# A change to a kernel

A Trainium2 kernel in raw Bass. Each change is traced through the code before it is run; then its result is given, and at the end why.

## The inputs

From the reference program:

~~~python
D_MODEL = 1024
BATCH = 1
SEQ = 1024
DEPTH = 1
N_MIXERS = 3
NORM_EPS = 1e-6
POOL_WINDOWS = (2, 4, 8, 16)
POOL_GROUPS = len(POOL_WINDOWS)
POOL_CH = D_MODEL // POOL_GROUPS
SCONV_WIDTH = 3
SSM_EXPAND = 2
SSM_D_INNER = SSM_EXPAND * D_MODEL
SSM_HEAD_DIM = 64
SSM_HEADS = SSM_D_INNER // SSM_HEAD_DIM
SSM_GROUPS = 4
SSM_STATE = 128
SSM_CONV_WIDTH = 4
SSM_CHUNK = 128
SSM_CONV_DIM = SSM_D_INNER + 2 * SSM_GROUPS * SSM_STATE
SSM_IN_DIM = SSM_D_INNER + SSM_CONV_DIM + SSM_HEADS
MOE_GROUPS = 4
MOE_EXPERTS_PER_GROUP = 8
MOE_EXPERTS = MOE_GROUPS * MOE_EXPERTS_PER_GROUP
MOE_TOP_K = 2
MOE_D_FF = 512
MOE_BLOCK = 128
N_POOL_LAYERS = len(range(0, DEPTH, N_MIXERS))
N_SCONV_LAYERS = len(range(1, DEPTH, N_MIXERS))
N_SSM_LAYERS = len(range(2, DEPTH, N_MIXERS))
kernel_name = "hybrid_pool_conv_ssd_hmoe"
_drawn_inputs = setup_inputs
def setup_inputs(seed: int = 0) -> dict:
    key = jax.random.key(seed)
    ks = jax.random.split(key, 24)
    f32 = jnp.float32
    d = D_MODEL
    def nrm(k, shape, fan_in):
        return jax.random.normal(k, shape, f32) * (fan_in ** -0.5)
    def gain(k, shape):
        return 1.0 + 0.05 * jax.random.normal(k, shape, f32)
    dt0 = jnp.exp(jax.random.uniform(ks[13], (N_SSM_LAYERS, SSM_HEADS), f32)
                  * (np.log(0.1) - np.log(0.001)) + np.log(0.001))
    dt_bias = dt0 + jnp.log(-jnp.expm1(-dt0))
    a_log = jnp.log(jax.random.uniform(ks[14], (N_SSM_LAYERS, SSM_HEADS), f32, 1.0, 16.0))
    return {
        "x": jax.random.normal(ks[0], (BATCH, SEQ, d), f32),
        "norm_mix": gain(ks[1], (DEPTH, d)),
        "norm_ffn": gain(ks[2], (DEPTH, d)),
        "norm_final": gain(ks[3], (d,)),
        "pool_w": nrm(ks[4], (N_POOL_LAYERS, POOL_GROUPS, POOL_CH, POOL_CH), POOL_CH),
        "pool_scale": gain(ks[5], (N_POOL_LAYERS, d)),
        "sconv_in_w": nrm(ks[6], (N_SCONV_LAYERS, d, 3 * d), d),
        "sconv_taps": nrm(ks[7], (N_SCONV_LAYERS, SCONV_WIDTH, d), SCONV_WIDTH),
        "sconv_out_w": nrm(ks[8], (N_SCONV_LAYERS, d, d), d),
        "ssm_in_w": nrm(ks[9], (N_SSM_LAYERS, d, SSM_IN_DIM), d),
        "ssm_conv_w": nrm(ks[10], (N_SSM_LAYERS, SSM_CONV_WIDTH, SSM_CONV_DIM), SSM_CONV_WIDTH),
        "ssm_conv_b": 0.01 * jax.random.normal(ks[11], (N_SSM_LAYERS, SSM_CONV_DIM), f32),
        "ssm_dt_bias": dt_bias,
        "ssm_a_log": a_log,
        "ssm_d": gain(ks[12], (N_SSM_LAYERS, SSM_HEADS)),
        "ssm_norm_w": gain(ks[15], (N_SSM_LAYERS, SSM_D_INNER)),
        "ssm_out_w": nrm(ks[16], (N_SSM_LAYERS, SSM_D_INNER, d), SSM_D_INNER),
        "router_group_w": nrm(ks[17], (DEPTH, d, MOE_GROUPS), d),
        "router_group_b": 0.01 * jax.random.normal(ks[18], (DEPTH, MOE_GROUPS), f32),
        "router_expert_w": nrm(ks[19], (DEPTH, d, MOE_EXPERTS), d),
        "router_expert_b": 0.01 * jax.random.normal(ks[20], (DEPTH, MOE_EXPERTS), f32),
        "expert_w_gu": nrm(ks[21], (DEPTH, MOE_EXPERTS, d, 2 * MOE_D_FF), d),
        "expert_w_down": nrm(ks[22], (DEPTH, MOE_EXPERTS, MOE_D_FF, d), MOE_D_FF),
    }
def setup_inputs(seed=0):
    import zlib
    import numpy as np
    out = dict(_drawn_inputs(seed))
    spreads = {}
    factors = {'router_group_b': 3.305, 'router_expert_b': 4.576}
    for name, (base, spread) in spreads.items():
        noise = np.random.default_rng([zlib.crc32(name.encode()), seed]).standard_normal(out[name].shape)
        drawn = base * np.exp(spread * noise) if base else spread * noise
        out[name] = __import__('jax').numpy.asarray(drawn.astype(out[name].dtype))
    for name, factor in factors.items():
        out[name] = (out[name] * factor).astype(out[name].dtype)
    return out
~~~

## The kernel

This version passes the check below. Parts that the changes do not touch are left out, as marked.

~~~python
from contextlib import ExitStack
import numpy as np
import concourse.bass as bass
from concourse import mybir
def hybrid_pool_moe(nc, x, norm_mix, norm_ffn, norm_final, pool_w, pool_scale,
                    w_rg, b_rg, w_re, b_re, w_gu, w_down, out):
    f32, f32r, bf16 = mybir.dt.float32, mybir.dt.float32r, mybir.dt.bfloat16
    i32, u32 = mybir.dt.int32, mybir.dt.uint32
    ALU, ACT, AX = mybir.AluOpType, mybir.ActivationFunctionType, mybir.AxisListType.X
    P = 128
    TOKENS, D = x.shape[1], x.shape[2]
    TILES = TOKENS // P
# ... lines 13 to 15 left out
    NG = w_rg.shape[2]
    E = w_re.shape[2]
    NJ = E // NG
    NL = NG + E
    K = 2
    F = w_down.shape[2]
    KD, KF = D // P, F // P
    N = 512
    OVERFLOW = K * TOKENS // P - 1
    BLOCKS = E + OVERFLOW + 1
    FAR = 100000.0
# ... lines 27 to 39 stand in the diff
            return ctx.enter_context(nc.semaphore(name))
        KB = 1024
        ARENA = 204 * KB
        base = (nc.sbuf_base + 31) // 32 * 32
        ctx.enter_context(nc.sbuf_tensor("arena", [P, ARENA // 4], f32))
        def at(name, shape, dt, offset):
            return nc.alloc_sbuf_tensor_at(name, shape, dt, offset=base + offset)
# ... lines 47 to 57 stand in the diff
        hid = at("hid", [P, KF, P], f32, WORK + 18 * KB)
        h_hi = at("h_hi", [P, KF, P], f32r, WORK + 20 * KB)
        h_lo = at("h_lo", [P, KF, P], f32r, WORK + 22 * KB)
        ysb = at("ysb", [P, D], f32, WORK + 24 * KB)
# ... lines 62 to 76 left out
        iota_p = at("iota_p", [P, P], bf16, WORK + 20 * KB)
        iota_b = at("iota_b", [P, BLOCKS], f32, WORK + 20 * KB + 256)
        tile_no = at("tile_no", [P, K * TILES], f32, WORK + 20 * KB + 448)
        part_no = at("part_no", [P, 1], f32, WORK + 20 * KB + 512)
# ... lines 81 to 87 stand in the diff
        band_w = at("band_w", [P, NG, P], f32, RW + 20 * KB)
        halo_w = at("halo_w", [P, NG, HALO], f32, RW + 22 * KB)
        tri_f = at("tri_f", [P, P], f32, RW + 22 * KB + 256)
        nm_rows = at("nm_rows", [KD, P], f32, RW + 22 * KB + 768)
# ... lines 92 to 94 left out
        def room(first, last):
            cursor[0], cursor[1] = first, last
        def tmp(name, shape, dt=f32):
            size = int(np.prod(shape)) * (2 if dt == bf16 else 4)
            here = cursor[0]
            cursor[0] += (size + 31) // 32 * 32
            assert cursor[0] <= cursor[1], name
            return at(name, [P] + list(shape), dt, here)
        KT = K * TILES
# ... lines 104 to 114 stand in the diff
        t64 = [tmp(f"t64_{n}", [TILES, NJ]) for n in range(5)]
        t8 = [tmp(f"t8_{n}", [TILES]) for n in range(8)]
        room(WORK + 20 * KB + 576, WORK + 22 * KB)
        chosen = tmp("chosen", [TILES + 1, E], bf16)
        PAD = E // 2
        run = [tmp(f"run{n}", [PAD + E]) for n in range(2)]
# ... lines 121 to 127 stand in the diff
        k16 = [small(f"k16_{n}", [P, KT], f32) for n in range(4)]
        k16i = [small(f"k16i_{n}", [P, KT], i32) for n in range(2)]
        row16 = small("row16", [P, KT], bf16)
        slot = [small(f"slot{n}", [P, BLOCKS], f32) for n in range(2)]
        ident = small("ident", [P, P], f32)
        logit = small("logit", [P, TILES, NL], f32)
        bias = small("bias", [P, NL], f32)
        ss = small("ss", [P, TILES], f32)
        rs = small("rs", [P, TILES], f32)
        ss2 = small("ss2", [P, TILES], f32)
        rs2 = small("rs2", [P, TILES], f32)
        count0 = small("count0", [P, NG], f32)
        ncount0 = small("ncount0", [P, NG], f32)
# ... lines 141 to 150 stand in the diff
        psum = ctx.enter_context(nc.psum_tensor("psum", [P, 8, N], f32))
        bank = lambda b, n=1: psum[:, b:b + n, :].rearrange("p b n -> p (b n)")
        PT, PY, NXT, LG, MISC, SLOTS = bank(0, 2), bank(2, 2), bank(4, 2), bank(6), bank(7), bank(6)
        GU, Y, XT, HT = bank(0, 2), bank(2, 2), bank(4, 2), bank(6)
# ... lines 155 to 161 left out
        dve_step = sem("dve_step")
# ... lines 163 to 167 left out
        squares = sem("squares")
# ... lines 169 to 175 left out
        res_made = sem("res_made")
        squares2 = sem("squares2")
        nx_made = sem("nx_made")
# ... lines 179 to 185 left out
        e_shift = sem("e_shift")
        e_exp = sem("e_exp")
# ... lines 188 to 204 stand in the diff
        x_split = sem("x_split")
        silu_done = sem("silu_done")
# ... lines 207 to 209 left out
        h_split = sem("h_split")
        y_copied = sem("y_copied")
# ... lines 212 to 221 stand in the diff
        MAIN = E * PER_STEP
        def pair(s, j):
            if isinstance(s, int) and s == 0:
                return j
            if isinstance(s, int) and s == E:
                return PER_STEP * E - (PER_STEP - GU_PAIRS) + (j - GU_PAIRS)
            return s * PER_STEP + (j - (PER_STEP - GU_PAIRS))
        def slot_of(s0, j, ring):
# ... lines 230 to 243 stand in the diff
                with eng.Fori(0, n) as v:
                    body(v)
            return n
        @block.sync
        def _(sp):
            def load_x(i):
                sp.dma_start(res[:, i, :], x_rows[i * P:(i + 1) * P, :]).then_inc(x_in[i], 16)
            load_x(0)
            sp.dma_start(nm_rows[:], norm_mix.rearrange("a (j p) -> (a j) p", p=P)).then_inc(nm_in, 16)
            load_x(1)
            sp.dma_start(pw_in[:], pool_w[0].rearrange("g (j p) d -> p (g j) d", p=P)).then_inc(mix_w_in, 16)
            sp.dma_start(sc_all[:], pool_scale.to_broadcast([P, D])).then_inc(mix_w_in, 16)
            load_x(2)
            sp.dma_start(nf_all[:], norm_ffn.to_broadcast([P, D])).then_inc(nf_in, 16)
            sp.dma_start(wr_g[:], w_rg[0].rearrange("(p k) e -> p (k e)", k=KD)).then_inc(router_w_in, 16)
# ... lines 259 to 264 stand in the diff
                q = slot_of(s0, j, RAW)
                src = gu_rows if j < GU_PAIRS else dn_rows
# ... lines 267 to 276 stand in the diff
            main_steps(sp, step)
            sp.wait_ge(over_made, 1)
            n = sp.value_load(n_over[0:1, 0:1], min_val=0, max_val=OVERFLOW)
            with sp.If(n):
                with sp.Fori(0, n) as v:
                    e = sp.value_load(over_e[0:1, bass.ds(v, 1)], min_val=0, max_val=E - 1)
                    for j in range(PER_STEP):
                        sp.wait_ge(lo_done, v * PER_STEP + (MAIN - PER_STEP + j + 1))
                        src = gu_rows if j < GU_PAIRS else dn_rows
# ... lines 286 to 300 stand in the diff
            chain = [0]
            def link(ins):
                chain[0] += 1
                ins.then_inc(consts, 1)
                pool.wait_ge(consts, chain[0])
# ... lines 306 to 312 left out
            nc.gpsimd.affine_select(out=ident[:], in_=ident[:], compare_op=ALU.not_equal, fill=1.0,
                                    base=0, pattern=[[-1, P]], channel_multiplier=1)
            link(nc.gpsimd.affine_select(out=band_w[:], in_=band_w[:], compare_op=ALU.is_ge, fill=0.0,
                                         base=0, pattern=[[0, NG], [1, P]], channel_multiplier=-1))
            for g, w in enumerate(WINDOWS):
                last = nc.gpsimd.affine_select(out=band_w[:, g, :], in_=band_w[:, g, :],
# ... lines 319 to 321 left out
            for g, w in enumerate(WINDOWS):
                nc.gpsimd.affine_select(out=halo_w[:, g, :], in_=halo_w[:, g, :], compare_op=ALU.is_ge,
                                        fill=0.0, base=w - 1 - P, pattern=[[-1, HALO]],
                                        channel_multiplier=1)
            nc.gpsimd.affine_select(out=tri_f[:], in_=tri_f[:], compare_op=ALU.is_gt, fill=0.0,
                                    base=0, pattern=[[1, P]], channel_multiplier=-1)
            nc.gpsimd.iota(iota_p[:], [[1, P]], base=0, channel_multiplier=0,
# ... lines 329 to 335 stand in the diff
            nc.gpsimd.iota(steps7[:], [[P, OVERFLOW // 2]], base=P, channel_multiplier=0,
                           allow_small_or_imprecise_dtypes=True)
# ... lines 338 to 341 left out
            def store(i):
                pool.wait_ge(nx_made, i + 1)
# ... lines 344 to 347 left out
            for par in range(2):
                pool.wait_ge(nx_stored[par], 16 * (TILES // 2))
# ... lines 350 to 420 stand in the diff
                    act.wait_ge(pooled, i - XS + 2)
                nc.scalar.activation(xs_hi[:, i % XS, :], res[:, i, :], ACT.Identity,
                                     scale=rs[:, i:i + 1]).then_inc(xs_hi_done, 1)
            def split_pooled(i):
                act.wait_ge(pooled, i + 1)
                if i >= 1:
                    act.wait_ge(mixed, i)
                nc.scalar.activation(pt_hi[:].rearrange("p k t -> p (k t)"), PT, ACT.Copy)\
# ... lines 429 to 435 stand in the diff
                    act.wait_ge(logits_done, i - 1)
                nc.scalar.activation(nxT[:, i % 2, :, :].rearrange("p k t -> p (k t)"), NXT, ACT.Copy)\
# ... lines 438 to 443 left out
            nc.scalar.activation(pw_hi[:], pw[:], ACT.Copy).then_inc(pw_hi_done, 1)
# ... lines 445 to 457 left out
            def router_exps():
# ... lines 459 to 461 left out
                nc.scalar.activation(t8[3][:], t8[2][:], ACT.Exp).then_inc(e_exp, 1)
            def split_pair(s, s0, j, use):
                q = slot_of(s0, j, RAW)
                act.wait_ge(raw_in[q], use)
                if not (isinstance(s, int) and pair(s, j) < SPLIT):
# ... lines 467 to 476 stand in the diff
                    .then_inc(x_hi_done, 1)
            def silu_block(s, gu_end):
                act.wait_ge(pair_used, gu_end)
                if not (isinstance(s, int) and s == 0):
                    act.wait_ge(hid_made, s)
                nc.scalar.activation(silu[:], GU[:, 0:F], ACT.Silu).then_inc(silu_done, 1)
            def split_h_block(s, dn_end):
# ... lines 484 to 486 left out
                nc.scalar.activation(h_hi[:].rearrange("p k t -> p (k t)"), HT, ACT.Copy)\
                    .then_inc(h_hi_done, 1)
            def copy_y(s, dn_end):
# ... lines 490 to 502 stand in the diff
                        if s0 < E:
                            split_x_block(s)
                    if s0 == 0 and j == SPLIT:
# ... lines 506 to 512 stand in the diff
            copy_y(E - 1, MAIN)
            act.wait_ge(over_made, 1)
            n = act.value_load(n_over[0:1, 0:1], min_val=0, max_val=OVERFLOW)
            with act.If(n):
# ... lines 517 to 523 stand in the diff
                    split_x_block(v + E)
                    for j in range(GU_PAIRS):
                        over_pair(j)
                    silu_block(v + E, first + GU_PAIRS)
                    split_h_block(v + E, first)
# ... lines 529 to 545 stand in the diff
            def link(ins):
                chain[0] += 1
                ins.then_inc(dve_step, 1)
                dve.wait_ge(dve_step, chain[0])
            V = nc.vector
            def scale_x(i):
                dve.wait_ge(squares, i + 1)
                V.reciprocal(rs[:, i:i + 1], rs[:, i:i + 1]).then_inc(scales, 1)
# ... lines 554 to 559 left out
            for g, w in enumerate(WINDOWS):
                last = V.tensor_scalar(count0[:, g:g + 1], count0[:, g:g + 1], float(w), None, ALU.min)
# ... lines 562 to 579 left out
            last.then_inc(pw_made, 1)
# ... lines 581 to 591 left out
            V.tensor_tensor(pw_lo[:], pw[:], pw_hi[:].bitcast(f32), ALU.subtract).then_inc(pw_split, 1)
# ... lines 593 to 598 left out
            def add_mixed(i):
# ... lines 600 to 607 left out
                last.then_inc(res_made, 1)
            def norm_2(m):
                dve.wait_ge(squares2, m + 1)
# ... lines 611 to 614 left out
                V.scalar_tensor_tensor(nx[:, m % 2, :, :].rearrange("t k p -> t p k"),
# ... lines 616 to 618 left out
                                       ALU.mult, ALU.mult).then_inc(nx_made, 1)
# ... lines 620 to 636 left out
            def low_first(j):
                dve.wait_ge(hi_done, j + 1)
                V.tensor_tensor(w_lo[:, j, :], raw[:, j, :], w_hi[:, j, :].bitcast(f32),
                                ALU.subtract).then_inc(lo_done, 1)
            def bc(ap, axis, shape):
                return ap.unsqueeze(axis).to_broadcast(shape)
# ... lines 643 to 690 left out
            ends = a[:, PAD:]
# ... lines 692 to 697 left out
            V.tensor_copy(k16[1][:], k16i[0][:])
            link(V.tensor_tensor(prod[:], pick[:], e32[1][:].unsqueeze(1).unsqueeze(1).to_broadcast(SK),
                                 ALU.mult))
            link(V.tensor_reduce(by_k(k16[2][:]), prod[:], AX, ALU.add))
# ... lines 702 to 735 stand in the diff
                q = slot_of(s0, j, SPLIT)
                V.tensor_tensor(w_lo[:, q, :], raw[:, slot_of(s0, j, RAW), :],
                                w_hi[:, q, :].bitcast(f32), ALU.subtract).then_inc(lo_done, 1)
# ... lines 739 to 751 left out
            def low_h(s):
                dve.wait_ge(h_hi_done, s + 1)
# ... lines 754 to 760 stand in the diff
                        hidden(s - 1)
                        if s0 < E:
# ... lines 763 to 768 stand in the diff
                        low_pair(s, s0, j)
            main_steps(dve, step)
            dve.wait_ge(over_made, 1)
            n = dve.value_load(n_over[0:1, 0:1], min_val=0, max_val=OVERFLOW)
            with dve.If(n):
                with dve.Fori(0, n) as v:
                    def over_pair(j):
                        dve.wait_ge(hi_done, v * PER_STEP + (MAIN + j + 1))
                        V.tensor_tensor(w_lo[:, j % SPLIT, :], raw[:, j, :],
                                        w_hi[:, j % SPLIT, :].bitcast(f32), ALU.subtract)\
                            .then_inc(lo_done, 1)
# ... lines 780 to 782 left out
                    hidden(v + E)
# ... lines 784 to 802 stand in the diff
            pe.wait_ge(consts, 2)
            pe.wait_ge(nm_in, 16)
            nc.tensor.transpose(MISC[:, 0:KD], nm_rows[:], ident[0:KD, 0:KD]).then_inc(nm_turned, 1)
            def pool_tile(i):
# ... lines 807 to 811 left out
                for c in range(KD):
# ... lines 813 to 816 left out
                    for n, (xs, par, mask, c0, width) in enumerate(terms):
                        last = mm(PT[:, c0:c0 + width], xs[:, par, cols], mask,
                                  start=(n == 0), stop=(n == len(terms) - 1))
                last.then_inc(pooled, 1)
            def mix_tile(i):
# ... lines 822 to 824 left out
                if i >= 1:
                    pe.wait_ge(res_made, i)
# ... lines 827 to 832 left out
                last.then_inc(mixed, 1)
            def turn_tile(i):
                pe.wait_ge(nx_made, i + 1)
# ... lines 836 to 839 left out
                last.then_inc(nx_turned, 1)
            def logits_tile(i):
# ... lines 842 to 847 left out
                last.then_inc(logits_done, 1)
# ... lines 849 to 862 left out
            for i in range(TILES):
                last = mm(MISC[:, (i + 1) * E:(TILES + 1) * E].rearrange("p (i e) -> p i e", e=E), ones[:],
                          chosen[:, i:i + 1, :].to_broadcast([P, TILES - i, E]),
                          start=False, stop=(i == TILES - 1))
            last.then_inc(ranked, 1)
            pe.wait_ge(rows_made, 1)
            for n in range(KT):
                for hot in (part_of, tile_of):
                    last = mm(SLOTS[:, 0:BLOCKS], is_row[:, n, :], hot[:, n, :],
                              start=(n == 0 and hot is part_of), stop=(n == KT - 1 and hot is tile_of))
            last.then_inc(slotted, 1)
            def products(dst, hi, lo, j0, chunks, slot, cols=1024):
                for c in range(2):
                    ch = j0 + c
                    for a, b in ((hi, w_hi), (hi, w_lo), (lo, w_hi)):
                        for n in range(2):
                            last = mm(dst[:, n * N:(n + 1) * N], a[:, ch, :],
                                      b[:, slot, c * D + n * N:c * D + (n + 1) * N],
# ... lines 881 to 893 stand in the diff
                if not (isinstance(s, int) and s == 0):
                    pe.wait_ge(h_split, s)
                for c in range(KF):
                    last = nc.tensor.transpose(HT[:, c * P:(c + 1) * P], hid[:, c, :], ident[:])
                last.then_inc(hid_turned, 1)
            def gu_pair(s, j, q, slot):
# ... lines 900 to 903 left out
                pe.wait_ge(lo_done, q + 1)
                products(GU, x_hi, x_lo, 2 * j, KD, slot).then_inc(pair_used, 1)
            def dn_pair(s, j, q, slot):
                if j == 0:
                    pe.wait_ge(h_split, s + 1)
                    if not (isinstance(s, int) and s == 0):
                        pe.wait_ge(y_copied, s)
# ... lines 911 to 926 stand in the diff
                    turn_h(s)
            main_steps(pe, step)
            pe.wait_ge(over_made, 1)
# ... lines 930 to 936 stand in the diff
                    for j in range(GU_PAIRS, PER_STEP):
                        dn_pair(v + E, j - GU_PAIRS, v * PER_STEP + (MAIN + j), j % SPLIT)
_INS = ["x", "norm_mix", "norm_ffn", "norm_final", "pool_w", "pool_scale", "router_group_w",
# ... lines 940 to 953 left out
~~~

## The check

Each version is built for the chip and then run in the instruction-level simulator with its race detector on. The run must end, and the outputs must be finite and agree with the reference within bounds. A version can fail by a data race, a semaphore race, a deadlock, NaN or inf, wrong values, a read of memory that it has not written, or a refusal by the build. The simulator fills memory that was never written with NaN and refuses most reads of bytes that still belong to an earlier tile. The race detector takes semaphore waits and drains, with what follows from them, as order. Queue order serves between TensorE's matmuls and transposes, except in the row-tile case below; on another engine it does not order a compute instruction's write after an earlier compute instruction's read, whatever the distance. It also counts as data races, when nothing orders them, two engines on one PSUM bank and 32-partition quadrant, reads included; two matmuls from different row tiles of one tiling mode into one bank and quadrant; and two Pool instructions in which different Q7 cores both read or both write the same 16 partitions, the cores being counted from each operand's start partition. A wait on an engine's compute instruction covers its earlier compute instructions. Most reads of SBUF or PSUM bytes last written under another tensor's name are refused, padding included.

## Change 1, to the kernel above

~~~diff
--- before.py
+++ after.py
@@ -27,13 +27,14 @@
     PAIR = 2 * D
     PER_STEP = (KD + KF) // 2
     GU_PAIRS = KD // 2
-    RAW, SPLIT = 2 * PER_STEP, 3
+    RAW, SPLIT = 15, 3
+    UNROLL = 5
     gu_rows = w_gu[0].rearrange("e (p k) f -> e p (k f)", k=KD)
     dn_rows = w_down[0].rearrange("e (p k) d -> e p (k d)", k=KF)
     x_rows = x[0]
     out_rows = out[0]
     normed = nc.dram_tensor("normed", [TOKENS, D], f32).ap()
-    expert_out = nc.dram_tensor("expert_out", [K * TOKENS, D], f32).ap()
+    total = nc.dram_tensor("total", [TOKENS, D], f32).ap()
     ctx = ExitStack()
     with ctx:
         def sem(name):
@@ -47,11 +48,14 @@
         def small(name, shape, dt):
             return ctx.enter_context(nc.sbuf_tensor(name, shape, dt))
         raw = at("raw", [P, RAW, PAIR], f32, 0)
-        HI, LO, RES, WORK = 96 * KB, 120 * KB, 144 * KB, 176 * KB
+        EXTRA, HI, LO, WORK = 120 * KB, 128 * KB, 152 * KB, 176 * KB
+        RES_SLOT = RAW - 4
+        RES = RES_SLOT * 8 * KB
         w_hi = at("w_hi", [P, SPLIT, PAIR], f32r, HI)
         w_lo = at("w_lo", [P, SPLIT, PAIR], f32r, LO)
         res = at("res", [P, TILES, D], f32, RES)
-        xg = at("xg", [P, 2, D], f32, WORK)
+        nfin = at("nfin", [P, D], f32, EXTRA)
+        xg = at("xg", [P, D], f32, WORK)
         x_hi = at("x_hi", [P, KD, P], f32r, WORK + 8 * KB)
         x_lo = at("x_lo", [P, KD, P], f32r, WORK + 12 * KB)
         silu = at("silu", [P, F], f32, WORK + 16 * KB)
@@ -81,7 +85,7 @@
         steps7 = at("steps7", [P, OVERFLOW // 2], f32, WORK + 20 * KB + 544)
         junk = at("junk", [P, D], bf16, WORK + 22 * KB)
         nf_all = at("nf_all", [P, D], f32, WORK + 24 * KB)
-        RW = (RAW - 3) * 4 * PAIR
+        RW = RES - 3 * 4 * PAIR
         pw_in = at("pw_in", [P, KD, 2 * P], f32, RW)
         pw = at("pw", [P, KD, 2 * P], f32, RW + 8 * KB)
         sc_all = at("sc_all", [P, D], f32, RW + 16 * KB)
@@ -104,11 +108,13 @@
         room(WORK + 8 * KB, WORK + 16 * KB)
         pick = tmp("pick", [K, TILES, E])
         prod = tmp("prod", [K, TILES, E])
+        part_of = tmp("part_of", [KT, BLOCKS], bf16)
+        room(EXTRA + 4 * KB, EXTRA + 8 * KB)
         is_row = tmp("is_row", [KT, P], bf16)
         room(WORK + 24 * KB, WORK + 28 * KB)
         byg = tmp("byg", [TILES, NG, NJ])
         over = tmp("over", [E, OVERFLOW // 2])
-        part_of = tmp("part_of", [KT, BLOCKS], bf16)
+        is_blk = tmp("is_blk", [KT, BLOCKS], bf16)
         room(WORK + 22 * KB, WORK + 24 * KB)
         t32 = [tmp(f"t32_{n}", [TILES, NG]) for n in range(2)]
         first_g = tmp("first_g", [TILES, NG])
@@ -121,7 +127,8 @@
         e32 = [tmp(f"e32_{n}", [E]) for n in range(2)]
         room(WORK + 16 * KB, WORK + 18 * KB)
         tile_of = tmp("tile_of", [KT, BLOCKS], bf16)
-        room(WORK + 19 * KB + 768 + 256 - 0, WORK + 20 * KB)
+        gate_of = [at(f"gate_of{n}", [P, KT, BLOCKS], bf16, WORK + where)
+                   for n, where in enumerate((4 * KB, 4 * KB + 1536, 18 * KB))]
         late = at("late", [P, OVERFLOW + 1, E], f32, WORK + 16 * KB)
         late_n = at("late_n", [P, OVERFLOW + 1], f32, WORK + 24 * KB + 128)
         gexp = at("gexp", [P, TILES, NG], f32, WORK + 24 * KB)
@@ -141,10 +148,13 @@
         fix0 = small("fix0", [P, NG], f32)
         eps = small("eps", [P, 1], f32)
         nm = small("nm", [P, KD], f32)
-        gate = small("gate", [P, K, TILES], f32)
+        gate = small("gate", [P, KT], f32)
+        gate_rest = small("gate_rest", [P, 2, KT], f32)
+        gate_part = small("gate_part", [P, 3, KT], bf16)
+        gate_all = small("gate_all", [P, BLOCKS], f32)
+        gate_now = small("gate_now", [P, 1], f32)
         src_all = small("src_all", [P, BLOCKS], i32)
-        dst_all = small("dst_all", [P, BLOCKS], i32)
-        src_now = small("src_now", [P, 2], i32)
+        src_now = small("src_now", [P, 1], i32)
         dst_now = small("dst_now", [P, 1], i32)
         over_e = small("over_e", [P, OVERFLOW + 1], i32)
         n_over = small("n_over", [P, 1], i32)
@@ -188,17 +198,23 @@
         chosen_made = sem("chosen_made")
         ranked = sem("ranked")
         rows_made = sem("rows_made")
-        part_of_made = sem("part_of_made")
+        is_blk_made = sem("is_blk_made")
         tile_of_made = sem("tile_of_made")
         slotted = sem("slotted")
         tables_made = sem("tables_made")
+        gate_parts = sem("gate_parts")
+        gate_of_made = sem("gate_of_made")
+        gates_slotted = sem("gates_slotted")
+        gates_made = sem("gates_made")
+        res_stored = sem("res_stored")
         over_made = sem("over_made")
         raw_in = [sem(f"raw_in{i}") for i in range(RAW)]
         hi_done = sem("hi_done")
         lo_done = sem("lo_done")
         pair_used = sem("pair_used")
         idx_now = sem("idx_now")
-        gathered = [sem(f"gathered{i}") for i in range(2)]
+        gathered = sem("gathered")
+        gate_put = sem("gate_put")
         xg_clear = sem("xg_clear")
         x_turned = sem("x_turned")
         x_hi_done = sem("x_hi_done")
@@ -212,10 +228,7 @@
         y_stored = sem("y_stored")
         y_in = [sem(f"y_in{i}") for i in range(TILES)]
         nfin_in = sem("nfin_in")
-        total_made = sem("total_made")
         squares3 = sem("squares3")
-        scales3 = sem("scales3")
-        scaled3 = sem("scaled3")
         out_made = sem("out_made")
         out_stored = sem("out_stored")
         block = ctx.enter_context(nc.Block())
@@ -230,14 +243,15 @@
             return pair(s0, j) % ring
         def parts(s0):
             return [j for j in range(PER_STEP) if (j < GU_PAIRS or s0 > 0) and (j >= GU_PAIRS or s0 < E)]
-        def main_steps(eng, step, last=2):
+        def main_steps(eng, step):
+            turns = (E - 5) // UNROLL
             for s in range(3):
-                step(s, s)
-            with eng.Fori(0, (E - 2 - last) // 2) as i:
-                for u in (3, 4):
-                    step(i * 2 + u, u)
-            for s in range(E + 1 - last, E + 1):
-                step(s, s)
+                step(s, s, 0)
+            with eng.Fori(0, turns) as i:
+                for u in range(3, 3 + UNROLL):
+                    step(i * UNROLL + u, u, i)
+            for s in range(3 + turns * UNROLL, E + 1):
+                step(s, s, 0)
         def overflow_blocks(eng, body):
             n = eng.value_load(n_over[0:1, 0:1], min_val=0, max_val=OVERFLOW)
             with eng.If(n):
@@ -259,6 +273,8 @@
             sp.dma_start(wr_e[:], w_re[0].rearrange("(p k) e -> p (k e)", k=KD)).then_inc(router_w_in, 16)
             for i in range(3, TILES):
                 load_x(i)
+            sp.dma_start(nfin[:], norm_final.rearrange("(a d) -> a d", a=1).to_broadcast([P, D]))\
+                .then_inc(nfin_in, 16)
             sp.dma_start(bias[:, 0:NG], b_rg.to_broadcast([P, NG])).then_inc(bias_in, 16)
             sp.dma_start(bias[:, NG:NL], b_re.to_broadcast([P, E])).then_inc(bias_in, 16)
             def load(s, s0, j, e):
@@ -267,10 +283,17 @@
                 c = j if j < GU_PAIRS else j - GU_PAIRS
                 sp.dma_start(raw[:, q, :], src[bass.ds(e, 1), :, c * PAIR:(c + 1) * PAIR]
                              .rearrange("a p n -> (a p) n")).then_inc(raw_in[q], 16)
-            def step(s, s0):
+            def step(s, s0, turn):
                 for j in parts(s0):
-                    if isinstance(s, int) and pair(s, j) == RAW - 3:
+                    if isinstance(s, int) and pair(s, j) == RES_SLOT - 3:
                         sp.wait_ge(pw_split, 1)
+                    if isinstance(s, int) and RES_SLOT <= pair(s, j) < RAW:
+                        for i in (2 * (pair(s, j) - RES_SLOT), 2 * (pair(s, j) - RES_SLOT) + 1):
+                            sp.wait_ge(res_made, i + 1)
+                            sp.dma_start(total[i * P:(i + 1) * P, :], res[:, i, :])\
+                                .then_inc(res_stored, 16)
+                        sp.wait_ge(nx_made, i + 1)
+                        sp.wait_ge(res_stored, 16 * (i + 1))
                     if not (isinstance(s, int) and pair(s, j) < RAW):
                         sp.wait_ge(lo_done, pair(s, j) - RAW + 1)
                     load(s, s0, j, s if j < GU_PAIRS else s - 1)
@@ -286,15 +309,12 @@
                         c = j if j < GU_PAIRS else j - GU_PAIRS
                         sp.dma_start(raw[:, j, :], src[bass.ds(e, 1), :, c * PAIR:(c + 1) * PAIR]
                                      .rearrange("a p n -> (a p) n")).then_inc(raw_in[j], 16)
-            sp.wait_ge(lo_done, n * PER_STEP + MAIN)
             sp.wait_ge(y_stored, n * 16 + 16 * E)
-            by_choice = expert_out.rearrange("(k i p) d -> i p k d", k=K, p=P)
             for i in range(TILES):
-                sp.dma_start(raw[:, i, :].rearrange("p (k d) -> p k d", k=K), by_choice[i])\
-                    .then_inc(y_in[i], 16)
+                sp.dma_start(raw[:, i, 0:D], total[i * P:(i + 1) * P, :]).then_inc(y_in[i], 16)
             for i in range(TILES):
                 sp.wait_ge(out_made, i + 1)
-                sp.dma_start(out_rows[i * P:(i + 1) * P, :], raw[:, i, 0:D]).then_inc(out_stored, 16)
+                sp.dma_start(out_rows[i * P:(i + 1) * P, :], raw[:, i, D:2 * D]).then_inc(out_stored, 16)
             sp.wait_ge(out_stored, 16 * TILES)
         @block.gpsimd
         def _(pool):
@@ -329,7 +349,7 @@
                            allow_small_or_imprecise_dtypes=True)
             nc.gpsimd.iota(iota_b[:], [[1, BLOCKS]], base=0, channel_multiplier=0,
                            allow_small_or_imprecise_dtypes=True)
-            nc.gpsimd.iota(tile_no[:], [[P, KT]], base=0, channel_multiplier=0,
+            nc.gpsimd.iota(tile_no[:], [[0, K], [P, TILES]], base=0, channel_multiplier=0,
                            allow_small_or_imprecise_dtypes=True)
             nc.gpsimd.iota(part_no[:], [[0, 1]], base=1, channel_multiplier=1,
                            allow_small_or_imprecise_dtypes=True)
@@ -350,71 +370,71 @@
             pool.wait_ge(nx_turned, TILES)
             nc.gpsimd.memset(xg[:], 0.0).then_inc(xg_clear, 1)
             pool.wait_ge(xg_clear, 1)
-            pool.wait_ge(part_of_made, 1)
+            pool.wait_ge(is_blk_made, 1)
             hot = [P, KT, BLOCKS]
-            nc.gpsimd.tensor_tensor(tile_of[:], part_of[:], tile_no[:].unsqueeze(2).to_broadcast(hot),
+            nc.gpsimd.tensor_tensor(tile_of[:], is_blk[:], tile_no[:].unsqueeze(2).to_broadcast(hot),
                                     ALU.mult).then_inc(tile_of_made, 1)
             pool.wait_ge(tables_made, 1)
             def last_row(s, rows):
                 return rows - 1 if isinstance(s, int) else pool.snap((s | (rows - 1)) & (rows - 1))
-            def gather(s, s0, copies):
-                par = s0 % 2
-                col = s if isinstance(s, int) else bass.ds(s, 1)
-                nc.gpsimd.tensor_copy(src_now[:, par:par + 1],
-                                      src_all[:, s:s + 1] if isinstance(s, int) else src_all[:, col])\
-                    .then_inc(idx_now, 1)
+            def column(s):
+                return slice(s, s + 1) if isinstance(s, int) else bass.ds(s, 1)
+            def gather(s, copies):
+                nc.gpsimd.tensor_copy(src_now[:], src_all[:, column(s)]).then_inc(idx_now, 1)
                 pool.wait_ge(idx_now, copies)
                 pool.indirect_dma_start(
-                    out=xg[:, par, :], out_offset=None, in_=normed[:, :],
-                    in_offset=bass.IndirectOffsetOnAxis(ap=src_now[:, par:par + 1].bitcast(u32), axis=0),
-                    bounds_check=last_row(s, TOKENS), oob_is_err=False).then_inc(gathered[par], 16)
+                    out=xg[:], out_offset=None, in_=normed[:, :],
+                    in_offset=bass.IndirectOffsetOnAxis(ap=src_now[:].bitcast(u32), axis=0),
+                    bounds_check=last_row(s, TOKENS), oob_is_err=False).then_inc(gathered, 16)
             def scatter(s, copies):
-                if not (isinstance(s, int) and s == 0):
+                if isinstance(s, int) and s == 0:
+                    pool.wait_ge(res_stored, 16 * TILES)
+                    pool.wait_ge(gates_made, 1)
+                else:
                     pool.wait_ge(y_stored, s * 16)
-                nc.gpsimd.tensor_copy(dst_now[:],
-                                      dst_all[:, s:s + 1] if isinstance(s, int) else dst_all[:, bass.ds(s, 1)])\
-                    .then_inc(idx_now, 1)
+                nc.gpsimd.tensor_copy(gate_now[:], gate_all[:, column(s)]).then_inc(gate_put, 1)
+                nc.gpsimd.tensor_copy(dst_now[:], src_all[:, column(s)]).then_inc(idx_now, 1)
                 pool.wait_ge(idx_now, copies)
                 pool.wait_ge(y_copied, s + 1)
                 pool.indirect_dma_start(
-                    out=expert_out[:, :],
+                    out=total[:, :],
                     out_offset=bass.IndirectOffsetOnAxis(ap=dst_now[:].bitcast(u32), axis=0),
                     in_=ysb[:], in_offset=None,
-                    bounds_check=last_row(s, K * TOKENS), oob_is_err=False).then_inc(y_stored, 16)
-            gather(0, 0, 1)
-            gather(1, 1, 2)
-            def step(s, s0):
-                if s0 < E - 2:
+                    bounds_check=last_row(s, TOKENS), oob_is_err=False,
+                    compute_op=ALU.add).then_inc(y_stored, 16)
+            gather(0, 1)
+            pool.wait_ge(gate_parts, 1)
+            for n in range(3):
+                last = nc.gpsimd.tensor_tensor(gate_of[n][:], is_blk[:],
+                                               gate_part[:, n, :].unsqueeze(2).to_broadcast(hot), ALU.mult)
+            last.then_inc(gate_of_made, 1)
+            def step(s, s0, turn):
+                if s0 < E - 1:
                     pool.wait_ge(x_turned, s + 1)
-                    gather(s + 2, s0 + 2, 2 * s + (2 if s0 else 3))
+                    gather(s + 1, s * 2 + (1 if s0 else 2))
                 if s0 > 0:
-                    scatter(s - 1, 2 * s + 3 if s0 < E - 2 else 2 * E - (E - s0))
-            main_steps(pool, step, 4)
+                    scatter(s - 1, s * 2 + 2 if s0 < E - 1 else E + s)
+            main_steps(pool, step)
             pool.wait_ge(over_made, 1)
             n = pool.value_load(n_over[0:1, 0:1], min_val=0, max_val=OVERFLOW)
             with pool.If(n):
                 with pool.Fori(0, n) as v:
                     pool.wait_ge(x_turned, v + E)
-                    gather(v + E, 0, v * 2 + (2 * E + 1))
+                    gather(v + E, v * 2 + (2 * E + 1))
                     scatter(v + E, v * 2 + (2 * E + 2))
-            pool.wait_ge(nfin_in, 16)
-            for m in range(TILES):
-                pool.wait_ge(scaled3, m + 1)
-                nc.gpsimd.tensor_tensor(raw[:, m, 0:D], raw[:, m, D:2 * D], nf_all[:], ALU.mult)\
-                    .then_inc(out_made, 1)
         @block.scalar
         def _(act):
             chain = [0]
-            def root_mean_square(where, i, sums, roots):
+            def root_mean_square(where, rows, i, sums, roots):
                 chain[0] += 1
-                nc.scalar.activation(where, res[:, i, :], ACT.Square, accum_out=sums[:, i:i + 1])\
+                nc.scalar.activation(where, rows, ACT.Square, accum_out=sums[:, i:i + 1])\
                     .then_inc(act_step, 1)
                 act.wait_ge(act_step, chain[0])
                 return nc.scalar.activation(roots[:, i:i + 1], sums[:, i:i + 1], ACT.Sqrt,
                                             scale=1.0 / D, bias=eps[:])
             def square(i):
                 act.wait_ge(x_in[i], 16)
-                root_mean_square(junk[:], i, ss, rs).then_inc(squares, 1)
+                root_mean_square(junk[:], res[:, i, :], i, ss, rs).then_inc(squares, 1)
             def split_x(i):
                 act.wait_ge(scales, i + 1)
                 if i >= XS:
@@ -429,7 +449,7 @@
                     .then_inc(pt_hi_done, 1)
             def square_2(i):
                 act.wait_ge(res_made, i + 1)
-                root_mean_square(junk[:], i, ss2, rs2).then_inc(squares2, 1)
+                root_mean_square(junk[:], res[:, i, :], i, ss2, rs2).then_inc(squares2, 1)
             def copy_turned(i):
                 act.wait_ge(nx_turned, i + 1)
                 if i >= 2:
@@ -467,10 +487,10 @@
                     act.wait_ge(pair_used, pair(s, j) - SPLIT + 1)
                 nc.scalar.activation(w_hi[:, slot_of(s0, j, SPLIT), :], raw[:, q, :], ACT.Copy)\
                     .then_inc(hi_done, 1)
-            def uses(s, s0, j):
+            def uses(s, s0, j, turn):
                 if isinstance(s, int):
                     return 16 * (pair(s, j) // RAW + 1)
-                return (s - s0) * 8 + 16 * (pair(s0, j) // RAW + 1)
+                return turn * (16 * UNROLL * PER_STEP // RAW) + 16 * (pair(s0, j) // RAW + 1)
             def split_x_block(s):
                 act.wait_ge(x_turned, s + 1)
                 nc.scalar.activation(x_hi[:].rearrange("p k t -> p (k t)"), XT, ACT.Copy)\
@@ -490,13 +510,14 @@
                 act.wait_ge(pair_used, dn_end)
                 if not (isinstance(s, int) and s == 0):
                     act.wait_ge(y_stored, s * 16)
-                nc.scalar.activation(ysb[:], Y, ACT.Copy).then_inc(y_copied, 1)
-            def step(s, s0):
+                act.wait_ge(gate_put, s + 1)
+                nc.scalar.activation(ysb[:], Y, ACT.Identity, scale=gate_now[:]).then_inc(y_copied, 1)
+            def step(s, s0, turn):
                 js = parts(s0)
                 for j in js:
                     if s0 == 0 and j == 0:
                         act.wait_ge(mixed, TILES)
-                    if s0 == 0 and j == SPLIT:
+                    if s0 == 0 and j == 1:
                         router_exps()
                     if s0 >= 1 and j == js[0]:
                         silu_block(s - 1, pair(s - 1, GU_PAIRS - 1) + 1 if s0 > 1 else GU_PAIRS)
@@ -506,7 +527,7 @@
                         split_x_block(s)
                     if s0 >= 1 and j == (2 if s0 < E else PER_STEP - 1):
                         split_h_block(s - 1, None if s0 == 1 else pair(s - 1, PER_STEP - 1) + 1)
-                    split_pair(s, s0, j, uses(s, s0, j))
+                    split_pair(s, s0, j, uses(s, s0, j, turn))
                     if s0 >= 2 and j == (2 if s0 < E else PER_STEP - 1):
                         copy_y(s - 2, pair(s - 1, PER_STEP - 1) + 1)
             main_steps(act, step)
@@ -517,7 +538,7 @@
                 with act.Fori(0, n) as v:
                     first = v * PER_STEP + MAIN
                     def over_pair(j):
-                        act.wait_ge(raw_in[j], v * 16 + 16 * (MAIN // RAW + 1))
+                        act.wait_ge(raw_in[j], v * 16 + 16 * ((MAIN - 1 - j) // RAW + 2))
                         act.wait_ge(pair_used, first + (j - SPLIT + 1))
                         nc.scalar.activation(w_hi[:, j % SPLIT, :], raw[:, j, :], ACT.Copy)\
                             .then_inc(hi_done, 1)
@@ -529,17 +550,9 @@
                     for j in range(GU_PAIRS, PER_STEP):
                         over_pair(j)
                     copy_y(v + E, first + PER_STEP)
-            act.wait_ge(y_stored, n * 16 + 16 * E)
-            act.dma_start(nf_all[:], norm_final.rearrange("(a d) -> a d", a=1).to_broadcast([P, D]))\
-                .then_inc(nfin_in, 16)
-            for i in range(TILES + 1):
-                if i < TILES:
-                    act.wait_ge(total_made, i + 1)
-                    root_mean_square(raw[:, i, 0:D], i, ss, rs).then_inc(squares3, 1)
-                if i >= 1:
-                    act.wait_ge(scales3, i)
-                    nc.scalar.activation(raw[:, i - 1, D:2 * D], res[:, i - 1, :], ACT.Identity,
-                                         scale=rs[:, i - 1:i]).then_inc(scaled3, 1)
+            for i in range(TILES):
+                act.wait_ge(y_in[i], 16)
+                root_mean_square(junk[:], raw[:, i, 0:D], i, ss, rs).then_inc(squares3, 1)
         @block.vector
         def _(dve):
             chain = [0]
@@ -702,34 +715,38 @@
             link(V.scalar_tensor_tensor(k16[3][:], k16[1][:], 0.0, k16[2][:], ALU.is_gt, ALU.mult))
             link(V.tensor_tensor(k16[3][:], k16[3][:], k16[1][:], ALU.add))
             link(V.tensor_tensor(k16[3][:], k16[3][:], k16[0][:], ALU.add))
-            V.tensor_tensor(part_of[:], bc(iota_b[:], 1, [P, KT, BLOCKS]), bc(k16[3][:], 2, [P, KT, BLOCKS]),
-                            ALU.is_equal).then_inc(part_of_made, 1)
+            V.tensor_tensor(is_blk[:], bc(iota_b[:], 1, [P, KT, BLOCKS]), bc(k16[3][:], 2, [P, KT, BLOCKS]),
+                            ALU.is_equal).then_inc(is_blk_made, 1)
             V.tensor_tensor(is_row[:], bc(iota_p[:], 1, [P, KT, P]), bc(row16[:], 2, [P, KT, P]),
                             ALU.is_equal)
-            dve.wait_ge(tile_of_made, 1)
-            V.tensor_scalar(part_of[:], part_of[:], part_no[:], None, ALU.mult).then_inc(rows_made, 1)
+            V.tensor_scalar(part_of[:], is_blk[:], part_no[:], None, ALU.mult).then_inc(rows_made, 1)
             V.tensor_copy(n_over[:], ends[:, E - 1:E])
             dve.wait_ge(slotted, 1)
             link(V.tensor_copy(slot[0][:], SLOTS[:, 0:BLOCKS]))
             link(V.tensor_scalar(slot[1][:], slot[0][:], 0.0, FAR, ALU.is_equal, ALU.mult))
-            link(V.tensor_tensor(slot[0][:], slot[1][:], slot[0][:], ALU.add))
-            V.tensor_scalar(dst_all[:], slot[0][:], -1.0, None, ALU.add)
-            link(V.tensor_scalar(slot[1][:], slot[0][:], float(TOKENS), -float(TOKENS), ALU.is_gt, ALU.mult))
             V.scalar_tensor_tensor(src_all[:], slot[1][:], -1.0, slot[0][:], ALU.add, ALU.add)\
                 .then_inc(tables_made, 1)
             V.tensor_tensor(t32[0][:], gl, bc(t8[0][:], 2, S4), ALU.subtract).then_inc(g_shift, 1)
             V.tensor_tensor(t8[2][:], t8[4][:], t8[1][:], ALU.subtract).then_inc(e_shift, 1)
-            low_first(1)
+            link(V.tensor_tensor(late[:], bc(ends, 1, [P, OVERFLOW + 1, E]),
+                                 bc(iota_b[:, 0:OVERFLOW + 1], 2, [P, OVERFLOW + 1, E]), ALU.is_le))
+            link(V.tensor_reduce(late_n[:], late[:], AX, ALU.add))
+            V.tensor_scalar(over_e[:], late_n[:], float(E - 1), None, ALU.min).then_inc(over_made, 1)
             dve.wait_ge(g_exp, 1)
             link(V.tensor_reduce(t8[5][:], gexp[:], AX, ALU.add))
             dve.wait_ge(e_exp, 1)
             link(V.scalar_tensor_tensor(t8[6][:], t8[3][:], 1.0, t8[5][:], ALU.add, ALU.mult))
-            link(V.reciprocal(gate[:, 0, :], t8[6][:]))
-            V.tensor_tensor(gate[:, 1, :], gate[:, 0, :], t8[3][:], ALU.mult)
-            link(V.tensor_tensor(late[:], bc(ends, 1, [P, OVERFLOW + 1, E]),
-                                 bc(iota_b[:, 0:OVERFLOW + 1], 2, [P, OVERFLOW + 1, E]), ALU.is_le))
-            link(V.tensor_reduce(late_n[:], late[:], AX, ALU.add))
-            V.tensor_scalar(over_e[:], late_n[:], float(E - 1), None, ALU.min).then_inc(over_made, 1)
+            link(V.reciprocal(gate[:, 0:TILES], t8[6][:]))
+            link(V.tensor_tensor(gate[:, TILES:KT], gate[:, 0:TILES], t8[3][:], ALU.mult))
+            left = gate[:]
+            for n in range(3):
+                last = V.tensor_copy(gate_part[:, n, :], left)
+                if n < 2:
+                    link(last)
+                    link(V.tensor_tensor(gate_rest[:, n, :], left, gate_part[:, n, :], ALU.subtract))
+                    left = gate_rest[:, n, :]
+            last.then_inc(gate_parts, 1)
+            low_first(1)
             low_first(2)
             def low_pair(s, s0, j):
                 dve.wait_ge(hi_done, pair(s, j) + 1)
@@ -754,7 +771,7 @@
                 V.tensor_tensor(h_lo[:].rearrange("p k t -> p (k t)"), HT,
                                 h_hi[:].rearrange("p k t -> p (k t)").bitcast(f32), ALU.subtract)\
                     .then_inc(h_split, 1)
-            def step(s, s0):
+            def step(s, s0, turn):
                 js = parts(s0)
                 for j in js:
                     if s0 >= 1 and j == js[0]:
@@ -763,6 +780,9 @@
                             low_x(s)
                     if s0 == 0 and j == SPLIT:
                         low_x(s)
+                    if s0 == 1 and j == 0:
+                        dve.wait_ge(gates_slotted, 1)
+                        V.tensor_copy(gate_all[:], MISC[:, 0:BLOCKS]).then_inc(gates_made, 1)
                     if s0 >= 1 and j == (2 if s0 < E else PER_STEP - 1):
                         low_h(s - 1)
                     if s0 > 0 or j >= SPLIT:
@@ -784,19 +804,12 @@
                     low_h(v + E)
                     for j in range(GU_PAIRS, PER_STEP):
                         over_pair(j)
-            for i in range(TILES + 1):
-                if i < TILES:
-                    dve.wait_ge(y_in[i], 16)
-                    for k in range(K):
-                        last = V.scalar_tensor_tensor(res[:, i, :], raw[:, i, k * D:(k + 1) * D],
-                                                      gate[:, k, i:i + 1], res[:, i, :],
-                                                      ALU.mult, ALU.add)
-                        if k < K - 1:
-                            link(last)
-                    last.then_inc(total_made, 1)
-                if i >= 1:
-                    dve.wait_ge(squares3, i)
-                    V.reciprocal(rs[:, i - 1:i], rs[:, i - 1:i]).then_inc(scales3, 1)
+            dve.wait_ge(nfin_in, 16)
+            for i in range(TILES):
+                dve.wait_ge(squares3, i + 1)
+                link(V.reciprocal(rs[:, i:i + 1], rs[:, i:i + 1]))
+                V.scalar_tensor_tensor(raw[:, i, D:2 * D], raw[:, i, 0:D], rs[:, i:i + 1], nfin[:],
+                                       ALU.mult, ALU.mult).then_inc(out_made, 1)
         @block.tensor
         def _(pe):
             mm = nc.tensor.matmul
@@ -881,13 +894,20 @@
                                       start=(ch == 0 and a is hi and b is w_hi),
                                       stop=(ch == chunks - 1 and a is lo))
                 return last
-            def turn_x(s, s0, landed):
-                pe.wait_ge(gathered[s0 % 2], landed)
+            def slot_gates():
+                pe.wait_ge(gate_of_made, 1)
+                for n in range(KT):
+                    for m in range(3):
+                        last = mm(MISC[:, 0:BLOCKS], is_row[:, n, :], gate_of[m][:, n, :],
+                                  start=(n == 0 and m == 0), stop=(n == KT - 1 and m == 2))
+                last.then_inc(gates_slotted, 1)
+            def turn_x(s):
+                pe.wait_ge(gathered, s * 16 + 16)
                 if not (isinstance(s, int) and s == 0):
                     pe.wait_ge(x_split, s)
                 for c in range(KD):
                     last = nc.tensor.transpose(XT[:, c * P:(c + 1) * P],
-                                               xg[:, s0 % 2, c * P:(c + 1) * P], ident[:])
+                                               xg[:, c * P:(c + 1) * P], ident[:])
                 last.then_inc(x_turned, 1)
             def turn_h(s):
                 pe.wait_ge(hid_made, s + 1)
@@ -911,16 +931,16 @@
                 pe.wait_ge(lo_done, q + 1)
                 last = products(Y, h_hi, h_lo, 2 * j, KF, slot)
                 last.then_inc(pair_used, 1)
-            turn_x(0, 0, 16)
-            def step(s, s0):
+            turn_x(0)
+            def step(s, s0, turn):
                 for j in parts(s0):
                     q = slot_of(s0, j, SPLIT)
                     if j < GU_PAIRS:
                         gu_pair(s, j, pair(s, j), q)
+                    if s0 == 0 and j == 1:
+                        slot_gates()
                     if j == GU_PAIRS - 1 and s0 < E - 1:
-                        landed = 16 * ((s + 1) // 2 + 1) if isinstance(s, int) else \
-                            (s - s0) * 8 + 16 * ((s0 + 1) // 2 + 1)
-                        turn_x(s + 1, s0 + 1, landed)
+                        turn_x(s + 1)
                     if j >= GU_PAIRS:
                         dn_pair(s - 1, j - GU_PAIRS, pair(s, j), q)
                 if s0 < E:
@@ -930,7 +950,7 @@
             n = pe.value_load(n_over[0:1, 0:1], min_val=0, max_val=OVERFLOW)
             with pe.If(n):
                 with pe.Fori(0, n) as v:
-                    turn_x(v + E, 0, v * 16 + 16 * (E // 2 + 1))
+                    turn_x(v + E)
                     for j in range(GU_PAIRS):
                         gu_pair(v + E, j, v * PER_STEP + (MAIN + j), j % SPLIT)
                     turn_h(v + E)
~~~

### Trace

1. Hunks in order.
- Constants: `RAW` 12 to 15, `UNROLL = 5`, DRAM `expert_out` becomes `total`.
- Memory map: HI, LO and RES move; `xg` shrinks to one slot; EXTRA and `nfin` are new.
- `RW = RES - 3 * 4 * PAIR`.
- Rooms: `part_of` goes behind `prod`, `is_row` to EXTRA+4 KiB, `is_blk` to WORK+24 KiB, and three `gate_of` are added.
- Small tensors: the gate tensors are added, `dst_all` goes.
- Semaphores: `part_of_made` becomes `is_blk_made`; gate, `res_stored` and single `gathered` semaphores are added.
- `main_steps`: five-step turns with a turn index.
- SP: `nfin` load, `res` stored to `total`, new tail.
- Pool: `tile_no` pattern, `tile_of` from `is_blk`, single gather, accumulating scatter, `gate_of`.
- ACT: `router_exps` earlier, `uses`, gate scaling in `copy_y`, new tail.
- DVE: `is_blk`/`part_of` split, `tile_of_made` wait removed, gate parts, `gate_all`, new tail.
- PE: `slot_gates` on MISC, one-slot `turn_x`.

2. Map. PAIR is 2048 fp32, so a raw slot is 8 KiB; 15 slots end at 120 KiB. EXTRA is 120 to 128, HI 128 to 152, LO 152 to 176, WORK 176 to 204. RES is 88 to 120, slots 11 to 14. RW is 64 to 88, slots 8 to 10. `is_row` takes 16*128*2 = 4096 bytes, exactly its room. `pick`, `prod`, `part_of` take 2048+2048+1536 from WORK+8 KiB, under the 8 KiB room. `byg`, `over`, `is_blk` take 1024+896+1536 = 3456 of 4096. The whole total includes `nc.sbuf_base`, which is not printed, so it cannot be formed exactly.

3. Do five-step turns keep the slots fixed? `turns` = 27//5 = 5, so steps 3 to 27 loop and 28 to 32 follow. A turn is 30 pairs, a multiple of 15 and of 3. Raw uses grow by 16*30/15 = 32 per turn, as `uses` says. Pair 15 (s=2, j=5) waits `lo_done` 1, which frees slot 0. In overflow, slot j has (191-j)//15 + 1 earlier uses, so `(MAIN - 1 - j) // RAW + 2` is the first overflow load. The counts agree.

4. Is `res` safe to overwrite by raw loads? Pairs 11 to 14 fall at s=2, j=1..4. For pair 11 SP waits `res_made` 1 and 2, stores tiles 0 and 1, then waits `nx_made` 2 and `res_stored` 32, the full sum of all issued stores. Pair 14 ends at 128. Pairs 8 to 10 follow `pw_split`, waited at `RES_SLOT - 3`. The printed readers are finished.

5. Pool indices. `idx_now` counts: gather(0) 1, step 0 gather(1) 2, step 1 gather(2) 3 and scatter(0) 4, step 30 61 and 62, step 31 63, step 32 64, overflow 65+2v and 66+2v. All match. `gate_now` is rewritten only after `y_stored` s*16, and scatter s-1 was issued only after `y_copied` s, so ACT has read the old scale. The accumulating scatters repeat no token within one block, since one expert takes a token once; between scatters `y_stored` waits for the full count, which meets the Trainium skill's DMA page warning on accumulating DMAs.

6. The slot tables. Which waits went with the removed lines? Before the change DVE had `dve.wait_ge(tile_of_made, 1)` ahead of the in-place `part_of` multiply, and that multiply incremented `rows_made`. Now DVE issues
`V.tensor_tensor(is_blk[:], ...)` with `is_blk_made`, then `is_row`, then
`V.tensor_scalar(part_of[:], is_blk[:], part_no[:], ...).then_inc(rows_made, 1)`,
with no wait on Pool.
Pool waits `is_blk_made`, then writes `tile_of` with `.then_inc(tile_of_made, 1)`, then waits `tables_made`.
PE runs `pe.wait_ge(rows_made, 1)` and in `for hot in (part_of, tile_of)` reads `hot[:, n, :]`.
Which wait orders Pool's write before PE's second matmul? `rows_made` is a DVE increment and DVE no longer waits on Pool after `is_blk`. Pool's only increment after the write is `tile_of_made`, which no printed line now waits on. Lines 849 to 862 of PE are left out, but they precede `ranked` and the diff leaves them unchanged. A `tile_of_made` wait there could not be met: `is_blk` is built from ranks that PE delivers with `ranked`, further down the same queue. Nothing orders the two.

7. Is the same write also unordered elsewhere? DVE later writes `late` at WORK+16 KiB, 2048 bytes over the 1536 of `tile_of`. DVE has waited `slotted`, which covers PE's reads but not Pool's write. That is a second unordered pair on the same bytes.

8. Would PE actually read before Pool finishes? Pool's product is 768 elements per partition; DVE must run 2048 elements for `is_row` and 768 for `part_of` before `rows_made`. Pool likely finishes first, so values may even come out right and a stale-name refusal is less likely. Without a semaphore the detector still sees a write and a read on two engines with no order.

9. A possible earlier race: `part_of` reads `is_blk` without a `link`. A DVE read after a DVE write with no wait is itself warned against by the skill's VectorE page: the drain does not make it safe. Here `is_blk` is written, `is_row` intervenes, then `is_blk` is read. No `link` stands between, since `is_blk_made` is waited only by Pool. If the detector asks semaphores of DVE for read-after-write, this too is a data race; the same letter.

10. Remaining places. `slot_gates` uses bank 7; GU, Y, XT and HT take banks 0 to 6, and `gates_slotted` precedes DVE's read. `gate_of[2]` lies under `hid`, but `hidden(0)` follows `silu_done`, which follows `pair_used` 4, issued on PE after `slot_gates`. `router_exps` at j=1 needs only `g_shift` and `e_shift`, which DVE gives before waiting `g_exp`, and `low_first(1)` now comes after, so no cycle forms. In the tail, `y_stored` at its full count implies every `lo_done`, so raw slots 0 to 7 are free; `junk` falls on `h_lo`, whose last PE read is likewise behind `y_stored`.

11. Weighing: the missing order between Pool's `tile_of` write and PE's read is present on every schedule and is met before the expert loop. The unlinked `is_blk` read falls in the same class and stands just before it. Counts, slots and the tail close. The forecast is a data race, on `tile_of` or just earlier on `is_blk`.

Verdict before the run: it fails with a data race (chance of passing: 4 in 100).

### Result

The version failed with a data race.

~~~text
RaceCondition: Single-core race (core 0)
READ(is_blk_98) without proper synchronization with prior op WRITE(is_blk_98) which is DVE instruction #134, but this READ is only synchronized with DVE instructions through #133.
Prior Instruction I-1993 : DVE TensorTensor wait:S[dve_step]>=48 out=[dt.bfloat16@is_blk_98_set:[[768, 128], [1, 768]]] in=[dt.float32@iota_b_77_set:[[48, 128], [0, 16], [1, 48]], dt.float32@k16_3_set:[[16, 128], [1, 16], [0, 48]]] op=AluOpType.is_equal  update:S[is_blk_made]++1
Current Instruction I-1995 : DVE TensorScalarPtr out=[dt.bfloat16@part_of_94_set:[[768, 128], [1, 768]]] in=[dt.bfloat16@is_blk_98_set:[[768, 128], [1, 768]], dt.float32@part_no_79_set:[[1, 128], [1, 1]]] op0=AluOpType.mult reverse0=False op1=AluOpType.bypass reverse1=False apply_transpose=False is_tensor_scalar_addr=False is_scalar_tensor_tensor=False is_tensor_tensor_scan=False negate_second_output=False  update:S[rows_made]++1
~~~

## Trying a fix

Step 9 found it: DVE #134, I-1993, writes `is_blk`, and I-1995 reads it for `part_of` while synchronized only through #133. Step 6's unordered `tile_of` shares its cause, the removed DVE wait on `tile_of_made`. Restoring that wait orders both.

~~~diff
--- before.py
+++ after.py
@@ -720,4 +720,5 @@
             V.tensor_tensor(is_row[:], bc(iota_p[:], 1, [P, KT, P]), bc(row16[:], 2, [P, KT, P]),
                             ALU.is_equal)
+            dve.wait_ge(tile_of_made, 1)
             V.tensor_scalar(part_of[:], is_blk[:], part_no[:], None, ALU.mult).then_inc(rows_made, 1)
             V.tensor_copy(n_over[:], ends[:, E - 1:E])
~~~

Pool raises `tile_of_made` only after waiting for `is_blk_made`, so the DVE wait covers the `is_blk` write as well as Pool's product. `rows_made` then carries both to PE, and the later `late` write also follows Pool. Pool needs nothing from `rows_made` before its product, so no cycle forms. No count changes. The remaining risk is a second fault in left-out memory residents, the gate tables or the new tail; the printed counts and overlays close. Chance of passing: 85 in 100.

The patched version passed the check.

The run confirms that the restored wait removes the reported race and that no second fault shows; the patched version was not run on a chip. It cures both gaps, but adds an order that `part_of` does not need: its multiply reads only `is_blk` and `part_no`, yet now follows Pool's product. A DVE wait on `is_blk_made` and a PE wait on `tile_of_made` beside `rows_made` would likely suffice.

## Why change 1 failed

The rule: a same-engine DVE read after write needs a semaphore wait, whether on the producer's own increment or on one that follows from it, or an explicit drain. The detector applies it, and the Trainium skill's VectorE page says that the pipeline flush after each DVE operation does not make such a read safe. Before the change, the wait in front of the in-place multiply ordered the DVE write through Pool.

That page also measured one intervening DVE operation as removing the staleness in its cases, and `is_row` intervenes, so harm on a chip from the named pair is unclear. The `tile_of` gap is between independent engines, which need a semaphore.

The trace in hindsight. Step 9 names the reported pair, as a conditional; step 6 found the removed wait behind it, and step 11 put its `tile_of` consequence first. The result settles step 9's doubt: the detector does ask for a wait, despite `is_row` between. Step 6 is false in "Pool's only increment after the write is `tile_of_made`": Pool later increments `idx_now`, `gathered` and `gate_of_made`, though only after `tables_made`, so its finding stands. The patched version closes step 6, because `rows_made` now follows Pool's write, and step 7 too, because DVE itself waits for that write before it reaches `late`. Step 8's timing is a guess. Step 10's account of what `router_exps` needs rests on left-out lines, as does step 6 in part on PE's.

To carry over. When an in-place update is split into two tensors and its cross-engine wait is dropped, check each order that wait carried: the same-engine DVE read after write, and the other engine's product read or overwritten downstream.
